# A change to a kernel

A Trainium2 kernel in raw Bass. Each change is traced through the code before it is run; then its result is given, and at the end why.

## The inputs

From the reference program:

~~~python
D_MODEL = 2048
BATCH = 1
SEQ = 256
DEPTH = 2
DEC_BATCH = 1
DEC_SEQ = 512
PAST_LEN = 128
HEAD_DIM = 64
N_HEADS_TOTAL = D_MODEL // HEAD_DIM
H_C = N_HEADS_TOTAL // 4
H_A = (N_HEADS_TOTAL - H_C) // 2
H_B = N_HEADS_TOTAL - H_C - H_A
KV_A = H_A // 4
KV_B = H_B // 4
KV_C = H_C // 4
C_PATTERNS = ((128, 1), (512, 4), (2048, 16))
N_C_GROUPS = len(C_PATTERNS)
D_MIX = (H_A + H_B + H_C) * HEAD_DIM
BLOCK = 128
WIN_A = 128
GRID_W = 64
ROPE_THETA = 10000.0
T5_BUCKETS = 32
T5_MAX_DISTANCE = 1024
N_BIAS_HEADS = H_A + N_C_GROUPS * H_C
RMS_EPS = 1e-6
NEG_INF = -1e30
SPLIT_SIZES = (
    H_A * HEAD_DIM, KV_A * HEAD_DIM, KV_A * HEAD_DIM, H_A * HEAD_DIM,
    H_B * HEAD_DIM, KV_B * HEAD_DIM, KV_B * HEAD_DIM, H_B * HEAD_DIM,
    N_C_GROUPS * H_C * HEAD_DIM, N_C_GROUPS * KV_C * HEAD_DIM, N_C_GROUPS * KV_C * HEAD_DIM, H_C * HEAD_DIM,
)
D_IN_PROJ = sum(SPLIT_SIZES)
kernel_name = "hybrid_parallel_group_encoder"
_drawn_inputs = setup_inputs
def setup_inputs(seed: int = 0) -> dict:
    key = jax.random.key(seed)
    ks = jax.random.split(key, 13)
    f32 = jnp.float32
    return {
        "x_prompt": jax.random.normal(ks[0], (BATCH, SEQ, D_MODEL), f32),
        "x_sample": jax.random.normal(ks[1], (DEC_BATCH, DEC_SEQ, D_MODEL), f32),
        "ln_g": 1.0 + 0.05 * jax.random.normal(ks[2], (DEPTH, D_MODEL), f32),
        "w_in": jax.random.normal(ks[3], (DEPTH, D_MODEL, D_IN_PROJ), f32) * D_MODEL ** -0.5,
        "q_norm_a": 1.0 + 0.05 * jax.random.normal(ks[4], (DEPTH, HEAD_DIM), f32),
        "k_norm_a": 1.0 + 0.05 * jax.random.normal(ks[5], (DEPTH, HEAD_DIM), f32),
        "sink_a": 0.5 * jax.random.normal(ks[6], (DEPTH, H_A), f32),
        "q_norm_b": 1.0 + 0.05 * jax.random.normal(ks[7], (DEPTH, HEAD_DIM), f32),
        "k_norm_b": 1.0 + 0.05 * jax.random.normal(ks[8], (DEPTH, HEAD_DIM), f32),
        "q_norm_c": 1.0 + 0.05 * jax.random.normal(ks[9], (DEPTH, HEAD_DIM), f32),
        "k_norm_c": 1.0 + 0.05 * jax.random.normal(ks[10], (DEPTH, HEAD_DIM), f32),
        "rel_bias": 0.1 * jax.random.normal(ks[11], (T5_BUCKETS, N_BIAS_HEADS), f32),
        "w_out": jax.random.normal(ks[12], (DEPTH, D_MIX, D_MODEL), f32) * D_MIX ** -0.5,
    }
def setup_inputs(seed=0):
    import zlib
    import numpy as np
    out = dict(_drawn_inputs(seed))
    spreads = {}
    factors = {'ln_g': 6.004,
     'q_norm_a': 8.0,
     'k_norm_a': 8.0,
     'sink_a': 8.0,
     'q_norm_b': 8.0,
     'k_norm_b': 8.0,
     'q_norm_c': 8.0,
     'k_norm_c': 8.0,
     'rel_bias': 8.0}
    for name, (base, spread) in spreads.items():
        noise = np.random.default_rng([zlib.crc32(name.encode()), seed]).standard_normal(out[name].shape)
        drawn = base * np.exp(spread * noise) if base else spread * noise
        out[name] = jnp.asarray(drawn.astype(out[name].dtype))
    for name, factor in factors.items():
        out[name] = (out[name] * factor).astype(out[name].dtype)
    return out
~~~

## The kernel

This version passes the check below. Parts that the changes do not touch are left out, as marked.

~~~python
import itertools
import math
from contextlib import ExitStack
import numpy as np
import concourse.bass as bass
from concourse import mybir
F32 = mybir.dt.float32
F32R = mybir.dt.float32r
ALU = mybir.AluOpType
ACT = mybir.ActivationFunctionType
AX_X = mybir.AxisListType.X
P = 128
# ... lines 13 to 15 left out
TOKENS = sum(SEQS)
TT = TOKENS // P
SEQ_TILES = ((0, 2), (2, 6))
DH = 64
H_A, H_B, H_C = 12, 12, 8
KV_A, KV_B, KV_C = 3, 3, 2
# ... lines 22 to 25 left out
CLASSES = 4
PACK = P // CLASSES
# ... lines 28 to 41 left out
NS_IN = (E - GATE_TILES * P) // SLAB
NS_OUT = D // SLAB
NS = NS_IN + NS_OUT
CHUNKS_IN = NS_IN * KC
# ... lines 46 to 95 left out
    at = {}
    for u in itertools.chain(*SLAB_UNITS):
        kind = UNITS[u][0]
        at[u] = count[kind]
# ... lines 100 to 105 left out
    for i, unit in enumerate(SLAB_UNITS[slab]):
# ... lines 107 to 114 left out
    for i, unit in enumerate(SLAB_UNITS[slab]):
# ... lines 116 to 121 left out
    lo, hi = next(x for x in SEQ_TILES if x[0] <= tile < x[1])
# ... lines 123 to 136 left out
    for i, unit in enumerate(SLAB_UNITS[slab]):
# ... lines 138 to 160 left out
    half = BUCKETS // 2
# ... lines 162 to 168 left out
    for kind, (radius, step, dilation) in enumerate(TABLE_REACH):
        tokens = ((TABLE_W[kind] + 1) * TABLE_P[kind] - 1 - np.arange(ROW_LEN[kind])) * step
        seen = (np.abs(tokens) <= radius) & (tokens % dilation == 0)
# ... lines 172 to 178 left out
    row = (pos // GRID_W).astype(np.float32)[:, :, None] * inv
# ... lines 180 to 183 left out
def attention_units():
# ... lines 185 to 187 left out
    quads = [unit("Q", "C", U_QC + g * H_C, U_KC + g * KV_C, U_VC + g * KV_C, j, g, 2 * g, 0, H_A + g * H_C + 4 * j, 0)
             for j in range(KV_C) for g in (1, 2)]
    a = [unit("A", "A", U_QA, U_KA, U_VA, j, 0, 0, 1, 4 * j, 0) for j in range(KV_A)]
    c = [unit("C", "C", U_QC, U_KC, U_VC, j, 0, 1, 1, H_A + 4 * j, (H_A + H_B) // 2) for j in range(KV_C)]
# ... lines 192 to 199 stand in the diff
def packed(unit):
    return unit["kind"] == "Q" and unit["g"] == 2
def unit_items(u):
    return [(u, hp, t) for hp in ((None,) if ATT_UNITS[u]["kind"] == "Q" else (0, 1)) for t in range(TT)]
def attention_items():
    order = [x for u in range(len(ATT_UNITS)) for x in unit_items(u)]
    items, steps = [], []
    for u, hp, t in order:
        unit = ATT_UNITS[u]
        lo, hi = next(x for x in SEQ_TILES if x[0] <= t < x[1])
# ... lines 210 to 217 left out
ITEMS, STEPS = attention_items()
SHIFTED = sorted({x["first"] + j * P for x in STEPS if x["kind"] == "C" and x["first"] % P for j in range(x["tiles"])})
assert SHIFTED == list(range(SHIFTED[0], SHIFTED[-1] + 1, P))
N_ITEMS, N_STEPS = len(ITEMS), len(STEPS)
# ... lines 222 to 227 left out
N_PACKED = sum(packed(x["unit"]) for x in ITEMS)
QUADS = [x for x in ITEMS if x["kind"] == "Q"]
N_PAIRS = sum(x["kind"] in "ABC" for x in ITEMS)
N_QUADS = sum(x["kind"] == "Q" for x in ITEMS)
# ... lines 232 to 236 left out
MIX_GROUPS = ((0, 4), (4, TT))
SUNK = np.cumsum([x["kind"] == "A" for x in STEPS]).tolist()
UNIT_FIRST = [min(i for i, it in enumerate(ITEMS) if it["u"] == u) for u in range(len(ATT_UNITS))]
CHUNK_ORDER = [ATT_UNITS[u]["chunk"] + hp for u in range(len(ATT_UNITS)) if ATT_UNITS[u]["kind"] != "Q" for hp in range(2)]
assert sorted(CHUNK_ORDER) == list(range(KC)) and all(a % 2 == 0 and b == a + 1 for a, b in zip(CHUNK_ORDER[::2], CHUNK_ORDER[1::2]))
TURNED_CHUNKS = [n for n, c in enumerate(CHUNK_ORDER) if c < (H_A + H_B) // 2]
BIAS_SETS = [(u, hp) for u, x in enumerate(ATT_UNITS) if x["kind"] != "B" for hp in ((None,) if x["kind"] == "Q" else (0, 1))]
BIAS_NO = {x: i for i, x in enumerate(BIAS_SETS)}
BIAS_LAST = [max(i for i, st in enumerate(STEPS) if (st["u"], st["hp"]) == x) for x in BIAS_SETS]
BIAS_FIRST_ITEM = [min(i for i, it in enumerate(ITEMS) if (it["u"], it["hp"]) == x) for x in BIAS_SETS]
UNIT_LAST = [max(i for i, st in enumerate(STEPS) if st["u"] == u) for u in range(len(ATT_UNITS))]
S_BANKS = 2
P_SLOTS = 4
P_COLS = 4 * P + 4
PT_BANKS = 2
PT_SLOTS = 4
Q_SLOTS = 4
KV_SLOTS = 2
PART_SLOTS = 8
STAT_SLOTS = 12
KEEP_SLOTS = 2
MIX_SLOTS = 2
GATE_SLOTS = 2
T_LAG = 3
# ... lines 261 to 263 left out
PAIR_LAG = 5
# ... lines 265 to 275 left out
assert N_PAIRS % STAT_SLOTS == 0 and STAT_SLOTS % TT == 0 and (N_PAIRS - N_MERGES) // 2 % TT == 0
# ... lines 277 to 283 stand in the diff
SECTION = [max(j for j in range(i + 1) if j == 0 or features_first(STEPS[j]) != features_first(STEPS[j - 1])) for i in range(N_STEPS)]
QUAD_TURNS = next(i for i, x in enumerate(STEPS) if x["kind"] != "Q") + V_LAG
UNIT_START = [min(i for i, st in enumerate(STEPS) if st["u"] == u) for u in range(len(ATT_UNITS))]
TURNED_UNITS = [u for u, x in enumerate(ATT_UNITS) if x["kind"] in "AB"]
VALUE_PLACE = dict(zip(TURNED_UNITS, (0, 1, 0, 0, 1, 0)))
# ... lines 289 to 310 left out
PER_LOAD = 2
# ... lines 312 to 333 left out
    at, slot = [], 0
# ... lines 335 to 340 left out
        slot = (out + CHUNKS_OUT) % W_RING
# ... lines 342 to 349 left out
        for slot in sorted(POST):
# ... lines 351 to 389 left out
PIECES_BY = piece_schedule()
# ... lines 391 to 400 left out
SPLIT_TURN = {c: turn_of_piece(split_after(c)) + (1 if split_after(c) else 0) for c in range(LEAD, CHUNKS_GATE + LEAD)}
SPLIT_AT = at_turns(SPLIT_TURN.items())
# ... lines 403 to 417 left out
def at_items(turns):
    table = {}
    for what, turn in turns:
        it = next((i for i in range(Q_SLOTS, N_ITEMS) if ITEMS[i - Q_SLOTS]["step"] >= turn), N_ITEMS)
        table.setdefault(it, []).append(what)
    return table
FIRST_LOADS = W_RAW
GATE_LOADS_AT = at_items((m, SPLIT_TURN[PER_LOAD * (m - W_RAW) + PER_LOAD - 1] + 1 if PER_LOAD * (m - W_RAW) + PER_LOAD - 1 >= LEAD else 0)
                         for m in range(W_RAW, CHUNKS_GATE // PER_LOAD + W_RAW))
# ... lines 427 to 435 stand in the diff
    with ExitStack() as ctx:
        def dram(name, shape):
            return nc.dram_tensor(name, shape, F32, kind="Internal").ap()
        def sem(name):
            return ctx.enter_context(nc.semaphore(name))
        heads_t = dram("heads_t", [TT, P, BLOCKS * P])
        keys_t = dram("keys_t", [KHEADS, DH, 2, TT, P])
        v_rows = dram("v_rows", [TOKENS, VHEADS * DH])
        mix_rows = dram("mix_rows", [KC, P, TOKENS])
        w_sums = dram("w_sums", [len(SUMS), KH, P, NH * SLAB])
# ... lines 446 to 452 stand in the diff
            size = 4 * int(np.prod(shape[1:]))
            at = (top[0] + 31) // 32 * 32
            top[0] = at + size
            return nc.alloc_sbuf_tensor_at(name, shape, dtype, offset=at)
        ln_cols = sb("ln_cols", [P, DEPTH * KC])
        half = sb("half", [P, UPS])
        minus_one = sb("minus_one", [P, 2])
        first = (top[0] - ROW_START + 511) // 512 * 512 + ROW_START
        top[0] = first
        act_hi = sb("act_hi", [P, KC, TOKENS], F32R)
        act_lo = sb("act_lo", [P, KC, TOKENS], F32R)
        after = top[0]
        top[0] = first + 4 * TOKENS * (KC // 2)
# ... lines 466 to 471 left out
        top[0] = first + 4 * TOKENS * (KC + KC // 2)
        rows_sb = sb("rows_sb", [N_BIAS, ROWS_ALL])
        assert top[0] <= after
        top[0] = after
# ... lines 476 to 483 left out
        here, top[0] = top[0], top[0] - 4 * (W_RING * SLAB - GATE_SHIFT - GATE_RING * SLAB)
        v_shift = sb("v_shift", [P, KV_C, len(SHIFTED), DH])
        assert top[0] <= here
        top[0] = here
# ... lines 488 to 492 left out
        top[0] = tables
        o_keep1 = sb("o_keep1", [P, TT, 2 * DH])
# ... lines 495 to 501 stand in the diff
        minus_max = sb("minus_max", [P, STAT_SLOTS, 2])
        denom = sb("denom", [P, STAT_SLOTS, 2])
        assert top[0] <= work, (top[0], work)
        top[0] = work
# ... lines 506 to 509 left out
        top[0] = work
# ... lines 511 to 517 left out
        top[0] = heads_end
        sum_in = sb("sum_in", [P, 2, 2, 2, SLAB])
# ... lines 520 to 547 stand in the diff
        pt_lo = sb("pt_lo", [P, 2, 4, 2, P], F32R)
        pt_end = top[0]
        top[0] = pt_end - 4 * Q_SLOTS * 4 * P
        quad_t = sb("quad_t", [P, Q_SLOTS, 4, P], F32R)
        top[0] = pt_end - 4 * Q_SLOTS * 4 * P
        o_keep0 = sb("o_keep0", [P, TT, 2 * DH])
        o_keep = (o_keep0, o_keep1)
        top[0] = pt_at
        prob_t = sb("prob_t", [P, PT_SLOTS, 4 * P])
        top[0] = max(top[0], pt_end)
# ... lines 558 to 560 left out
        top[0] = late
        ln_rows = sb("ln_rows", [DEPTH * KC, P])
        top[0] = late
# ... lines 564 to 566 left out
        bias = (bias0, bias1)
        top[0] = gates_from
        a_part = sb("a_part", [P, A_RING, 2, HALF], F32R)
        ends.append(top[0])
        top[0] = sums_from
# ... lines 572 to 576 left out
        bank = [ctx.enter_context(nc.psum_tensor(f"bank{i}", [P, SLAB], F32)) for i in range(8)]
# ... lines 578 to 580 left out
        o_bank = bank[4:6]
# ... lines 582 to 626 left out
        gate_tanh = sem("gate_tanh")
        gate_chain = sem("gate_chain")
# ... lines 629 to 646 left out
        part_loaded = sem("part_loaded")
        part_stored = [sem(f"part_stored{i}") for i in range(PART_SLOTS)]
# ... lines 649 to 651 left out
        exped = sem("exped")
# ... lines 653 to 655 left out
        pv_done = sem("pv_done")
# ... lines 657 to 664 stand in the diff
        merge_exps = sem("merge_exps")
# ... lines 666 to 673 left out
        v_hi_done = sem("v_hi_done")
# ... lines 675 to 700 left out
        def quad_taken(eng, l, quad):
            item = QUADS[quad]
            if packed(item["unit"]):
# ... lines 704 to 711 stand in the diff
            in_layer = sum(4 if x[1] is None else 2 for x in sets if BIAS_NO[x] <= b)
# ... lines 713 to 860 left out
            w = STEPS[i]["tiles"] * P
# ... lines 862 to 870 left out
            src = pt_bank[(l * N_STEPS + i) % PT_BANKS][:, 0:st["tiles"] * P].rearrange("p (j n) -> p j n", n=P)
            return src, parts[:, a % 2, 0:st["tiles"], st["r"], :]
# ... lines 873 to 877 left out
        def _(sp):
# ... lines 879 to 892 left out
            def store_values(l, s, t):
                sp.wait_ge(acc_copied, (l * NS_IN + s) * TT + t + 1)
                for u, n in V_RUNS[s]:
                    v0 = PLACE[SLAB_UNITS[s][u]]
                    sp.dma_start(v_rows[t * P:(t + 1) * P, v0 * DH:(v0 + n) * DH],
                                 raw[:, t, u * DH:(u + n) * DH]).then_inc(v_stored, 16)
            def stores(l, slot):
                for step, s, t in POST.get(slot, ()):
                    if step == "sums" and V_RUNS[s]:
                        store_values(l, s, t)
                    if step == "store" and HEAD_RUNS[s]:
# ... lines 904 to 906 left out
                        for part, e in itertools.product(range(2), range(2)):
# ... lines 908 to 919 left out
                            if nq < nb:
                                k0 = PLACE[SLAB_UNITS[s][first + nq]]
                                dst = keys_t[k0:k0 + nb - nq, :, part, t, :].rearrange("(b e) p c -> p b e c", e=2)[:, :, e, :]
                                sp.dma_start(dst, turned_from[:, nq // 2:nb // 2, :]).then_inc(heads_stored[i % 2], 16)
            def load_keys(l, u):
                unit = ATT_UNITS[u]
                slot, _ = kv_place(l, u)
                if u >= KV_SLOTS:
                    sp.wait_ge(scored, l * N_STEPS + UNIT_LAST[u - KV_SLOTS] + 1)
# ... lines 929 to 932 left out
# ... lines 933 to 941 stand in the diff
                    sp.wait_ge(pv_done, l * N_STEPS)
                if unit["kind"] == "Q":
# ... lines 944 to 950 stand in the diff
                    rows = slice(SHIFTED[0], SHIFTED[-1] + P)
# ... lines 952 to 974 stand in the diff
                        dst = bias[b % 2][at * PACK:(at + 1) * PACK, 0:2 * w].rearrange("p (s c) -> p s c", s=2)
                        src = bass.AP(bias_rows.tensor, row, [[1, PACK], [ROW_LEN[kind], 2], [1, w]])
                    elif unit["kind"] == "Q":
                        dst = bias[b % 2][:, 2 * h * w:2 * (h + 1) * w].rearrange("p (s c) -> p s c", s=2)
                        src = bass.AP(bias_rows.tensor, row, [[1, P], [ROW_LEN[kind], 2], [1, w]])
                    else:
                        dst = bias[b % 2][:, h * w:(h + 1) * w]
                        src = bass.AP(bias_rows.tensor, row, [[1, P], [1, w]])
                    sp.dma_start(dst, src).then_inc(bias_loaded[b % 2], 16)
# ... lines 984 to 993 left out
            def load_parts(l, mc):
                m = l * MERGES + mc
                if mc == 0:
                    for i in range(PART_SLOTS):
                        sp.wait_ge(part_stored[i], 16 * (l + 1) * (N_QUADS // PART_SLOTS))
# ... lines 999 to 1001 left out
# ... lines 1002 to 1014 stand in the diff
                sp.dma_start(mix_rows[n], mixed_t[:, at % MIX_SLOTS, :]).then_inc(mix_stored[at % MIX_SLOTS], 16)
            def load_mixed(l, n):
# ... lines 1017 to 1019 left out
                sp.dma_start(mixed_in(n, slice(0, TOKENS)), mix_rows[n]).then_inc(mixed_loaded[n // 2], 16)
# ... lines 1021 to 1039 left out
            def store_part(l, it):
                item = ITEMS[it]
                unit = item["unit"]
                q = l * N_QUADS + item["quad_no"]
# ... lines 1044 to 1054 stand in the diff
                for (lo, hi), src in zip(SEQ_TILES, x_slab(l, s, False)):
                    sp.dma_start(x_cols[:, X_PLACE[s], lo:hi, :], src.rearrange("(t p) n -> p t n", p=P)).then_inc(x_loaded[s], 16)
            def load_front():
                for (lo, hi), src in zip(SEQ_TILES, x_slab(0, 0, False)):
                    sp.dma_start(x_cols[:, X_PLACE[0], lo:hi, 0:FRONT], src[:, 0:FRONT].rearrange("(t p) n -> p t n", p=P)).then_inc(x_front, 16)
# ... lines 1060 to 1083 left out
            for l in range(DEPTH):
# ... lines 1085 to 1114 left out
                load_bias(l, 0)
                load_keys(l, 0)
# ... lines 1117 to 1127 stand in the diff
                    for i in PARTS_AT.get(it, ()):
                        store_part(l, i)
                    for u in KEYS_AT.get(it, ()):
# ... lines 1131 to 1138 stand in the diff
                        load_weights(l, CHUNKS_IN // PER_LOAD + m)
                    for q in EARLY_AT.get(it, ()):
# ... lines 1141 to 1177 left out
        def _(pe):
# ... lines 1179 to 1319 left out
                    high, low = (keys[:, part, :, :].rearrange("p t c -> p (t c)")[:, st["first"]:st["first"] + st["tiles"] * P]
                                 for part in range(2))
# ... lines 1322 to 1333 left out
                for j in range(st["tiles"]):
# ... lines 1335 to 1337 left out
            def pv(l, i):
# ... lines 1339 to 1346 left out
                else:
                    q = ITEMS[it]["quad_no"]
# ... lines 1349 to 1358 stand in the diff
                if st["t"] == 0 and st["hp"] != 1 and st["r"] != 1:
                    pe.wait_ge(v_loaded[kv], 16 * times)
# ... lines 1361 to 1377 stand in the diff
                st, item = STEPS[i], ITEMS[STEPS[i]["item"]]
# ... lines 1379 to 1384 left out
                for j in range(st["tiles"]):
                    values = v_split[VALUE_PLACE[st["u"]]][:, st["a"] + j, :]
                    pe.matmul(out, values, pt_hi[:, a % 2, j, :, :], start=(j == 0), stop=False)
                    last = pe.matmul(out, values, pt_lo[:, a % 2, j, :, :], start=False, stop=(j == st["tiles"] - 1))
# ... lines 1389 to 1439 left out
        def _(act):
            def split_hi(l, c):
                n = l * CHUNKS + c
                load, j = divmod(n, PER_LOAD)
                if j == 0:
                    act.wait_ge(w_loaded[load % W_RAW], LOAD_COUNT[load])
                if W_OLD[n] is not None:
                    chunk_used(act, W_OLD[n])
                nc.scalar.copy(w_hi[:, W_AT[n]:W_AT[n] + SLAB], w_raw[:, load % W_RAW, j, :]).then_inc(w_hi_done, 1)
# ... lines 1449 to 1505 left out
            def exp_step(l, i):
# ... lines 1507 to 1509 left out
                if packed(st["unit"]):
                    v = prob[:, n % P_SLOTS, 0:P]
                    nc.scalar.activation(v, v, ACT.Exp).then_inc(exped, 1)
                    return
                if st["kind"] == "Q":
# ... lines 1515 to 1523 stand in the diff
                cols = st["tiles"] * P + (1 if st["kind"] == "A" else 0)
                dst = src = prob[:, n % P_SLOTS, 0:cols]
# ... lines 1526 to 1531 left out
                nc.scalar.activation(dst, src, ACT.Exp, bias=minus_max[:, s, r:r + 1], scale=-1.0,
                                     accum_out=denom[:, s, r:r + 1]).then_inc(exped, 1)
            def pt_copy(l, i):
                if features_first(STEPS[i]):
                    src, dst = turned_views(act, l, i, pt_hi)
                    nc.scalar.copy(dst, src).then_inc(pt_act, 1)
                elif on_act(i):
                    copy_pt(act, nc.scalar.copy, l, i).then_inc(pt_act, 1)
# ... lines 1540 to 1547 stand in the diff
                k = TURNED_UNITS.index(u)
                if ATT_UNITS[u]["kind"] == "B" and ATT_UNITS[u - 1]["kind"] == "C":
# ... lines 1550 to 1552 left out
                if old:
                    act.wait_ge(pv_done, l * N_STEPS + UNIT_LAST[old[-1]] + 1)
                else:
# ... lines 1556 to 1562 stand in the diff
                act.wait_ge(pv_done, l * N_STEPS + i + 1)
# ... lines 1564 to 1567 left out
                nc.scalar.copy(fold[:], user_bank((item["kind"], STEPS[i]["item"]))[DH:P, 0:2 * P]).then_inc(folded, 1)
# ... lines 1569 to 1610 left out
            for l in range(DEPTH):
# ... lines 1612 to 1636 left out
                for i in range(N_LOOP):
                    quads = i < QUAD_TURNS
                    if ends_quad(i - MIX_LAG) and packed(STEPS[i - MIX_LAG]["unit"]):
                        take_packed(l, STEPS[i - MIX_LAG]["item"])
                    if ends_merge(i - KEEP_LAG):
# ... lines 1642 to 1649 stand in the diff
                        exp_step(l, i)
                    if 0 <= i - T_LAG < N_STEPS:
# ... lines 1652 to 1657 stand in the diff
                        gate_tanh_half(l, n, h)
# ... lines 1659 to 1675 left out
        def _(dve):
# ... lines 1677 to 1691 left out
            def split_lo(l, c):
                n = l * CHUNKS + c
                load, j = divmod(n, PER_LOAD)
                dve.wait_ge(w_hi_done, n + 1)
                nc.vector.tensor_tensor(w_lo[:, W_AT[n]:W_AT[n] + SLAB], w_raw[:, load % W_RAW, j, :],
                                        w_hi[:, W_AT[n]:W_AT[n] + SLAB].bitcast(F32), ALU.subtract).then_inc(w_lo_done, 1)
# ... lines 1698 to 1750 left out
            def head_lo(l, s, t):
                dve.wait_ge(turned_hi, HEAD_AT[l, s, t] + 1)
                for src, hi, lo in turned_parts(l, s, t):
                    ins = nc.vector.tensor_tensor(lo, src, hi.bitcast(F32), ALU.subtract)
                ins.then_inc(turned_lo, 1)
            def class_columns(l, i):
                return prob[:, (l * N_STEPS + i) % P_SLOTS, 0:P].rearrange("p (c k) -> p c k", c=CLASSES)
            def packed_minima(l, i, src, table):
                st, item = STEPS[i], ITEMS[STEPS[i]["item"]]
# ... lines 1760 to 1766 stand in the diff
                dve.wait_ge(packed_chain, 3 * p + 1)
                nc.vector.tensor_tensor(v, v, scores[:, :, 1, :], ALU.add).then_inc(packed_chain, 1)
                dve.wait_ge(packed_chain, 3 * p + 2)
# ... lines 1770 to 1780 stand in the diff
                unit, kind, width = st["unit"], st["kind"], st["tiles"] * P
# ... lines 1782 to 1789 stand in the diff
                    table = bias[b % 2]
                    if st["t"] == 0 and st["r"] != 1:
                        bias_in(dve, l, b)
                if kind == "Q":
# ... lines 1794 to 1796 left out
                    if q >= PART_SLOTS:
                        dve.wait_ge(part_stored[q % PART_SLOTS], 16 * (q // PART_SLOTS))
# ... lines 1799 to 1801 left out
                    for h in range(4):
                        last_col = (2 * h + (1 if st["t"] >= SEQ_TILES[1][0] else 0)) * P + P - 1
# ... lines 1804 to 1810 stand in the diff
                stat_free(dve, pair)
                least = minus_max[:, pair % STAT_SLOTS, st["r"]:st["r"] + 1]
                if kind == "B":
                    nc.vector.tensor_reduce(least, src[:, 0:width], AX_X, ALU.min).then_inc(biased, 1)
                    return
                first = 3e38
                if kind == "A":
                    head = l * H_A + unit["bias_head"] + 2 * st["hp"] + st["r"]
# ... lines 1819 to 1833 left out
            def invert(l, i):
                st = STEPS[i]
                pair = l * N_PAIRS + ITEMS[st["item"]]["pair_no"]
                dve.wait_ge(exped, l * N_STEPS + i + 1)
                v = denom[:, pair % STAT_SLOTS, st["r"]:st["r"] + 1]
                nc.vector.reciprocal(v, v).then_inc(recips, 1)
            def values_lo(l, u):
# ... lines 1841 to 1847 stand in the diff
# ... lines 1848 to 1850 left out
                if a == 0:
                    for j in range(PART_SLOTS):
                        dve.wait_ge(part_stored[j], 16 * (l + 1) * (N_QUADS // PART_SLOTS))
# ... lines 1854 to 1856 left out
                for r in range(2):
                    cols = slice(r * P, (r + 1) * P)
                    ins = nc.vector.tensor_tensor(mixed_t[r * DH:(r + 1) * DH, at % MIX_SLOTS, t * P:(t + 1) * P],
                                                  bank_of[0:DH, cols], fold[:, cols], ALU.add)
                ins.then_inc(mixed, 1)
# ... lines 1862 to 1872 stand in the diff
                    dve.wait_ge(merged, 2 * m)
                nc.vector.tensor_tensor(merge_min[:], part_min[0], part_min[1],
# ... lines 1875 to 1878 left out
                for g in range(2):
                    ins = nc.vector.tensor_tensor(merge_w[:, g * TT:(g + 1) * TT, :], merge_min[:],
# ... lines 1881 to 1966 left out
            for l in range(DEPTH):
# ... lines 1968 to 1995 left out
# ... lines 1996 to 2002 stand in the diff
# ... lines 2003 to 2007 left out
                    if not quads:
                        for c in SPLIT_AT.get(i, ()):
                            split_lo(l, CHUNKS_IN + c)
# ... lines 2011 to 2019 stand in the diff
# ... lines 2020 to 2049 left out
        def _(pool):
# ... lines 2051 to 2095 left out
                v = prob[:, n % P_SLOTS, 0:st["tiles"] * P]
# ... lines 2097 to 2115 left out
            def merge_back(l, mc, stage):
# ... lines 2117 to 2127 left out
                nc.gpsimd.tensor_tensor(views[0], views[0], views[1], ALU.add).then_inc(merge_parts, 1)
            for l in range(DEPTH):
                norm_rstd(l)
                pool.wait_ge(gains_scaled, l + 1)
                for slot in range(CHUNKS_IN):
                    for step, s, t in POST.get(slot, ()):
                        if step == "sums" and HEAD_RUNS[s]:
                            head_rstd(l, s, t)
# ... lines 2136 to 2143 stand in the diff
                    for mc, stage in merge_turns(i, PARTS_TURN, 2):
# ... lines 2145 to 2188 left out
~~~

## The check

Each version is built for the chip and then run in the instruction-level simulator with its race detector on. The run must end, and the outputs must be finite and agree with the reference within bounds. A version can fail by a data race, a semaphore race, a deadlock, NaN or inf, wrong values, a read of memory that it has not written, or a refusal by the build. The simulator fills memory that was never written with NaN and refuses most reads of bytes that still belong to an earlier tile.

## Change 1, to the kernel above

~~~diff
--- before.py
+++ after.py
@@ -192,8 +192,7 @@
     b = [unit("B", "B", U_QB, U_KB, U_VB, j, 0, None, 3, 0, H_A // 2) for j in range(KV_B)]
     return quads + a + c + b
 ATT_UNITS = attention_units()
-PART = 2 * DH + 4
-ROW = DH + 2
+SUM_AT, MIN_AT, ROW = DH, DH + 1, DH + 2
 C_REACH = C_PATTERNS[0][0] // 2
 C_KEYS = P + 2 * C_REACH
 assert C_KEYS % P == 0 and all((hi - lo) * P >= C_KEYS for lo, hi in SEQ_TILES)
@@ -277,7 +276,7 @@
 def features_first(st):
     return st["kind"] in "AB"
 def on_act(step):
-    return step % 2 == 1
+    return step % 2 == 1 or packed(STEPS[step]["unit"])
 ACT_COPIES = np.cumsum([features_first(x) or on_act(i) for i, x in enumerate(STEPS)]).tolist()
 DVE_COPIES = np.cumsum([features_first(x) or not on_act(i) for i, x in enumerate(STEPS)]).tolist()
 NORMED = np.cumsum([features_first(x) for x in STEPS]).tolist()
@@ -427,9 +426,12 @@
 MIX_STORES_AT = at_items((n, PRODUCT_TURN[n] + 2) for n in range(GATE_TILES))
 PARTS_AT = at_items((i, x["step"] + MIX_LAG) for i, x in enumerate(ITEMS) if x["kind"] == "Q")
 KEYS_AT = at_items((u, UNIT_LAST[u - KV_SLOTS] + 1) for u in range(KV_SLOTS, len(ATT_UNITS)))
-VALUES_IN_AT = at_items((u, UNIT_LAST[u - KV_SLOTS] + PAIR_LAG + 1) for u in range(KV_SLOTS, len(ATT_UNITS)))
+VALUES_IN_AT = at_items((u, UNIT_LAST[u - KV_SLOTS] + PAIR_LAG + 1) for u in range(KV_SLOTS, len(ATT_UNITS)) if not packed(ATT_UNITS[u]))
+BLOCKS_AT = at_items(((u, c), (UNIT_LAST[u - KV_SLOTS] + PAIR_LAG if u >= KV_SLOTS else 0) + c)
+                     for u, x in enumerate(ATT_UNITS) if packed(x) for c in range(CLASSES))
 MERGE_IN_AT = at_items((mc, end - 2 * TT + 1 + PAIR_LAG + 1 if mc == 0 else MERGE_END[mc - 1] + OWN_TURN + 2) for mc, end in enumerate(MERGE_END))
-BIASES_AT = at_items((b, BIAS_LAST[b - 2] + 1) for b in range(2, len(BIAS_SETS)))
+BIASES_AT = at_items(((b, heads), BIAS_LAST[b - 2] + 1 + (1 + heads[0] if BIAS_SETS[b][1] is None else 0))
+                     for b in range(2, len(BIAS_SETS)) for heads in (((0,), (1,), (2,), (3,)) if BIAS_SETS[b][1] is None else ((0, 1),)))
 EARLY_AT = at_items((q, EARLY_TURN) for q in range(A_EARLY))
 def build(nc, x_prompt, x_sample, ln_g, w_in, q_norm_a, k_norm_a, sink_a, q_norm_b, k_norm_b,
           q_norm_c, k_norm_c, rel_bias, w_out, selector, rope, identity, y_prompt, y_sample):
@@ -446,7 +448,7 @@
         x_mid = dram("x_mid", [TOKENS, D])
         rstd_rows = dram("rstd_rows", [TOKENS])
         bias_rows = dram("bias_rows", [N_BIAS, ROWS_ALL])
-        part_rows = dram("part_rows", [TOKENS, KV_C, 2, PART])
+        part_rows = dram("part_rows", [TOKENS, KV_C, 4, ROW])
         part_classes = dram("part_classes", [KV_C, TT, 4, P, ROW])
         top = [nc.sbuf_base]
         def sb(name, shape, dtype=F32):
@@ -495,7 +497,9 @@
         top[0] -= 4 * TT * 2 * DH
         v_split1 = sb("v_split1", [P, TT, 2 * DH], F32R)
         top[0] -= 4 * TT * 2 * DH
-        blocks1 = sb("blocks1", [P, TT // 2, CLASSES, DH])
+        blocks1 = sb("blocks1", [P, TT // 2, CLASSES, DH + 1])
+        top[0] -= 4 * (TT // 2) * CLASSES * (DH + 1)
+        top[0] += 4 * TT * 2 * DH
         merge_min = sb("merge_min", [P, TT, 2])
         merge_w = sb("merge_w", [P, 3 * TT, 2])
         merge_d = sb("merge_d", [P, 3 * TT, 2])
@@ -520,28 +524,25 @@
         sum_out = sb("sum_out", [P, len(SUMS), SLAB])
         ends.append(top[0])
         top[0] = work
-        part_out = sb("part_out", [P, PART_SLOTS, 2, PART])
+        part_out = sb("part_out", [P, PART_SLOTS, 4, ROW])
         top[0] = work
         mixed_t = sb("mixed_t", [P, MIX_SLOTS, TOKENS])
-        part_in0 = sb("part_in0", [P, TT, PART])
-        part_stat1 = sb("part_stat1", [P, TT, PART - 2 * DH])
+        part_in0 = sb("part_in0", [P, TT, 2, ROW])
         fold = sb("fold", [DH, 2 * P])
         tanh_t = sb("tanh_t", [P, HALF])
         top[0] = max(top[0], heads_from)
         q_t = sb("q_t", [P, Q_SLOTS, 2, P], F32R)
         k_t = sb("k_t", [P, KV_SLOTS, 2, TT, P], F32R)
-        v_t = sb("v_t", [P, KV_SLOTS, TT, DH])
+        v_t = sb("v_t", [P, KV_SLOTS, TT, DH + 1])
         v_split0 = sb("v_split0", [P, TT, 2 * DH], F32R)
         v_split = (v_split0, v_split1)
         top[0] -= 4 * TT * 2 * DH
-        blocks0 = sb("blocks0", [P, TT // 2, CLASSES, DH])
+        blocks0 = sb("blocks0", [P, TT // 2, CLASSES, DH + 1])
         blocks = (blocks0, blocks1)
-        top[0] -= 4 * TT * 2 * DH
-        part_in1 = sb("part_in1", [P, TT, 2 * DH])
-        class_rows = part_in0.rearrange("p t (r n) -> p t r n", n=ROW)
-        part_heads = (class_rows[:, :, :, 0:DH], part_in1.rearrange("p t (r d) -> p t r d", d=DH))
-        part_min = (class_rows[:, :, :, DH], part_stat1[:, :, 0:2])
-        part_sum = (class_rows[:, :, :, DH + 1], part_stat1[:, :, 2:4])
+        top[0] -= 4 * (TT // 2) * CLASSES * (DH + 1)
+        part_in1 = sb("part_in1", [P, TT, 2, ROW])
+        part_in = (part_in0, part_in1)
+        part_heads, part_sum, part_min = ([x[:, :, :, at] for x in part_in] for at in (slice(0, DH), SUM_AT, MIN_AT))
         prob = sb("prob", [P, P_SLOTS, P_COLS])
         pt_at = top[0]
         pt_hi = sb("pt_hi", [P, 2, 4, 2, P], F32R)
@@ -657,8 +658,8 @@
         part_taken = sem("part_taken")
         packed_taken = sem("packed_taken")
         packed_chain = sem("packed_chain")
-        packed_summed = sem("packed_summed")
-        blocks_zeroed = sem("blocks_zeroed")
+        blocks_cleared = sem("blocks_cleared")
+        ones_set = sem("ones_set")
         blocks_loaded = sem("blocks_loaded")
         merge_mins = sem("merge_mins")
         merge_args = sem("merge_args")
@@ -704,8 +705,6 @@
                 eng.wait_ge(packed_taken, l * N_PACKED + item["packed_no"] + 1)
             else:
                 eng.wait_ge(part_taken, l * (N_QUADS - N_PACKED) + item["open_no"] + 1)
-        def packed_part(slot):
-            return part_out[:, slot, :, :].rearrange("p h n -> p (h n)").rearrange("p (c n) -> p c n", n=ROW)
         def bias_in(eng, l, b):
             sets = [x for x in BIAS_SETS if BIAS_NO[x] % 2 == b % 2]
             each_layer = sum(4 if x[1] is None else 2 for x in sets)
@@ -933,9 +932,6 @@
             def load_values(l, u):
                 unit = ATT_UNITS[u]
                 slot, _ = kv_place(l, u)
-                if packed(unit):
-                    load_blocks(l, u)
-                    return
                 if u >= KV_SLOTS:
                     sp.wait_ge(pv_done, l * N_STEPS + UNIT_LAST[u - KV_SLOTS] + 1)
                 elif l > 0:
@@ -944,7 +940,7 @@
                     sp.wait_ge(v_stored, 16 * (l * V_STORES + V_BEFORE_LAST))
                 else:
                     sp.wait_ge(v_stored, 16 * V_STORES * (l + 1))
-                sp.dma_start(v_t[:, slot, :, :],
+                sp.dma_start(v_t[:, slot, :, 0:DH],
                              v_rows[:, unit["v"] * DH:(unit["v"] + 1) * DH].rearrange("(t p) n -> p t n", p=P))\
                     .then_inc(v_loaded[slot], 16)
                 if unit["kind"] == "C":
@@ -952,23 +948,23 @@
                     sp.dma_start(v_shift[:, unit["j"], :, :],
                                  v_rows[rows, unit["v"] * DH:(unit["v"] + 1) * DH].rearrange("(t p) n -> p t n", p=P))\
                         .then_inc(shifted_loaded[unit["j"]], 16)
-            def load_blocks(l, u):
+            def load_blocks(l, u, c):
                 unit = ATT_UNITS[u]
-                sp.wait_ge(blocks_zeroed, 2 * (l + 1))
+                sp.wait_ge(ones_set, 2 * CLASSES * (l + 1))
                 if u >= KV_SLOTS:
                     sp.wait_ge(pv_done, l * N_STEPS + UNIT_LAST[u - KV_SLOTS] + 1)
                 sp.wait_ge(v_stored, 16 * (l * V_STORES + V_BEFORE_LAST))
                 rows = v_rows[:, unit["v"] * DH:(unit["v"] + 1) * DH].rearrange("(h t m c) n -> h c m t n", h=2, t=TT // 2, c=CLASSES)
-                for half, c in itertools.product(range(2), range(CLASSES)):
-                    sp.dma_start(blocks[half][c * PACK:(c + 1) * PACK, :, c, :], rows[half, c]).then_inc(blocks_loaded, 16)
-            def load_bias(l, b):
+                for half in range(2):
+                    sp.dma_start(blocks[half][c * PACK:(c + 1) * PACK, :, c, 0:DH], rows[half, c]).then_inc(blocks_loaded, 16)
+            def load_bias(l, b, heads=range(4)):
                 u, hp = BIAS_SETS[b]
                 unit = ATT_UNITS[u]
                 if b >= 2:
                     sp.wait_ge(biased, l * N_STEPS + BIAS_LAST[b - 2] + 1)
                 kind = unit["table"]
                 w = TABLE_COLS[kind]
-                for h in range(4 if hp is None else 2):
+                for h in heads if hp is None else range(2):
                     row = (unit["bias_head"] + (h if hp is None else 2 * hp + h)) * ROWS_ALL + ROW_AT[kind]
                     if packed(unit):
                         at = h % 2 * 2 + h // 2
@@ -1002,13 +998,12 @@
                 if mc == 0:
                     sp.wait_ge(pv_done, l * N_STEPS + PAIRS[N_TURNED // 2 - 1]["step"] + 1)
                 j, hp = first["unit"]["j"], first["hp"]
-                src = part_rows[:, j, hp, :].rearrange("(t p) n -> p t n", p=P)
-                sp.dma_start(part_stat1[:], src[:, :, 2 * DH:PART]).then_inc(part_loaded, 16)
                 for lo, hi in SEQ_TILES:
                     for e, r in itertools.product(range(hi - lo), range(2)):
                         rows = part_classes[j, lo + e, 2 * r + hp].rearrange("(t p) n -> p t n", t=hi - lo)
-                        sp.dma_start(class_rows[e:P:hi - lo, lo:hi, r, :], rows).then_inc(part_loaded, 16)
-                sp.dma_start(part_in1[:], src[:, :, 0:2 * DH]).then_inc(part_loaded, 16)
+                        sp.dma_start(part_in0[e:P:hi - lo, lo:hi, r, :], rows).then_inc(part_loaded, 16)
+                sp.dma_start(part_in1.rearrange("p t r n -> p t (r n)"),
+                             part_rows[:, j, 2 * hp:2 * hp + 2, :].rearrange("(t p) r n -> p t (r n)", p=P)).then_inc(part_loaded, 16)
             def store_mixed(l, n):
                 at = l * KC + n
                 sp.wait_ge(gated, 2 * (at + 1))
@@ -1044,11 +1039,10 @@
                 quad_taken(sp, l, item["quad_no"])
                 first, step = token_order(item["t"], True)
                 if packed(unit):
-                    sp.wait_ge(packed_summed, l * N_PACKED + item["packed_no"] + 1)
                     dst = part_classes[unit["j"], item["t"]].rearrange("h (m c) n -> (h m) (c n)", c=CLASSES)
                 else:
-                    row = KV_C * 2 * PART
-                    dst = bass.AP(part_rows.tensor, first * row + unit["j"] * 2 * PART, [[step * row, P], [1, 2 * PART]])
+                    row = KV_C * 4 * ROW
+                    dst = bass.AP(part_rows.tensor, first * row + unit["j"] * 4 * ROW, [[step * row, P], [1, 4 * ROW]])
                 sp.dma_start(dst, part_out[:, q % PART_SLOTS, :, :].rearrange("p h n -> p (h n)"))\
                     .then_inc(part_stored[q % PART_SLOTS], 16)
             def load_x(l, s):
@@ -1117,11 +1111,10 @@
                 for it in range(Q_SLOTS):
                     load_item(l, it)
                 load_values(l, 0)
+                for t in range(TT):
+                    store_values(l, NS_IN - 1, t)
                 load_keys(l, 1)
                 load_bias(l, 1)
-                load_values(l, 1)
-                for t in range(TT):
-                    store_values(l, NS_IN - 1, t)
                 for it in range(Q_SLOTS, N_ITEMS + 1):
                     if it < N_ITEMS:
                         load_item(l, it)
@@ -1131,8 +1124,10 @@
                         load_keys(l, u)
                     for u in VALUES_IN_AT.get(it, ()):
                         load_values(l, u)
-                    for b in BIASES_AT.get(it, ()):
-                        load_bias(l, b)
+                    for u, c in BLOCKS_AT.get(it, ()):
+                        load_blocks(l, u, c)
+                    for b, heads in BIASES_AT.get(it, ()):
+                        load_bias(l, b, heads)
                     for mc in MERGE_IN_AT.get(it, ()):
                         load_parts(l, mc)
                     for m in GATE_LOADS_AT.get(it, ()):
@@ -1349,10 +1344,11 @@
                     o = o_bank[q % 2]
                     if q >= 2:
                         quad_taken(pe, l, q - 2)
+                pe.wait_ge(ones_set, 2 * CLASSES * (l + 1))
                 if packed(st["unit"]):
                     pe.wait_ge(blocks_loaded, 16 * 2 * CLASSES * (l * KV_C + st["unit"]["j"] + 1))
                     half, at = divmod(st["t"], TT // 2)
-                    pe.matmul(o[:, 0:CLASSES * DH], prob_t[:, n % PT_SLOTS, 0:P],
+                    pe.matmul(o[:, 0:CLASSES * (DH + 1)], prob_t[:, n % PT_SLOTS, 0:P],
                               blocks[half][:, at, :, :].rearrange("p c d -> p (c d)"), start=True, stop=True).then_inc(pv_done, 1)
                     return
                 kv, times = values_place(l, st["u"])
@@ -1361,17 +1357,17 @@
                 values = v_t[:, kv, :, :]
                 for j in range(st["tiles"]):
                     if st["kind"] == "Q":
-                        head, kt, first, end = j, st["a"], True, True
-                        tile = values[:, kt, :]
+                        out, first, end = o[:, j * (DH + 1):(j + 1) * (DH + 1)], True, True
+                        tile = values[:, st["a"], :]
                     else:
-                        head, first, end = st["r"], j == 0, j == st["tiles"] - 1
+                        out, first, end = o[:, st["r"] * DH:(st["r"] + 1) * DH], j == 0, j == st["tiles"] - 1
                         at = st["first"] + j * P
                         if at % P:
                             pe.wait_ge(shifted_loaded[st["unit"]["j"]], 16 * (l + 1))
                             tile = v_shift[:, st["unit"]["j"], SHIFTED.index(at), :]
                         else:
-                            tile = values[:, at // P, :]
-                    last = pe.matmul(o[:, head * DH:(head + 1) * DH], prob_t[:, n % PT_SLOTS, j * P:(j + 1) * P],
+                            tile = values[:, at // P, 0:DH]
+                    last = pe.matmul(out, prob_t[:, n % PT_SLOTS, j * P:(j + 1) * P],
                                      tile, start=first, stop=end)
                 last.then_inc(pv_done, 1)
             def pair_pv(l, i):
@@ -1515,9 +1511,7 @@
                     q = (l * N_QUADS + ITEMS[st["item"]]["quad_no"]) % PART_SLOTS
                     for h in range(4):
                         v = prob[:, n % P_SLOTS, h * P:(h + 1) * P]
-                        at = 2 * DH + h % 2
-                        ins = nc.scalar.activation(v, v, ACT.Exp, bias=part_out[:, q, h // 2, at:at + 1], scale=-1.0,
-                                                   accum_out=part_out[:, q, h // 2, at + 2:at + 3])
+                        ins = nc.scalar.activation(v, v, ACT.Exp, bias=part_out[:, q, h, MIN_AT:MIN_AT + 1], scale=-1.0)
                     ins.then_inc(exped, 1)
                     return
                 pair = l * N_PAIRS + ITEMS[st["item"]]["pair_no"]
@@ -1540,8 +1534,9 @@
             def take_packed(l, it):
                 item = ITEMS[it]
                 act.wait_ge(pv_done, l * N_STEPS + item["step"] + 1)
-                nc.scalar.copy(packed_part((l * N_QUADS + item["quad_no"]) % PART_SLOTS)[:, :, 0:DH],
-                               o_bank[item["quad_no"] % 2][:, 0:CLASSES * DH].rearrange("p (c n) -> p c n", n=DH)).then_inc(packed_taken, 1)
+                nc.scalar.copy(part_out[:, (l * N_QUADS + item["quad_no"]) % PART_SLOTS, :, 0:DH + 1],
+                               o_bank[item["quad_no"] % 2][:, 0:CLASSES * (DH + 1)].rearrange("p (c n) -> p c n", n=DH + 1))\
+                    .then_inc(packed_taken, 1)
             def values_hi(l, u):
                 kv, times = values_place(l, u)
                 act.wait_ge(v_loaded[kv], 16 * times)
@@ -1556,7 +1551,7 @@
                     act.wait_ge(pv_done, l * N_STEPS + QUADS[-1]["step"] + 1)
                 if VALUE_PLACE[u] == 1:
                     act.wait_ge(mix_turned, (l if k < KV_A else l + 1) * MERGES * len(MIX_GROUPS))
-                nc.scalar.copy(v_split[VALUE_PLACE[u]][:, :, 0:DH], v_t[:, kv, :, :]).then_inc(v_hi_done, 1)
+                nc.scalar.copy(v_split[VALUE_PLACE[u]][:, :, 0:DH], v_t[:, kv, :, 0:DH]).then_inc(v_hi_done, 1)
             def fold_pair(l, i):
                 item = ITEMS[STEPS[i]["item"]]
                 n = l * N_TURNED + item["turned_no"]
@@ -1642,8 +1637,9 @@
                         keep(l, STEPS[i - KEEP_LAG]["item"])
                     if ends_pair(i - FOLD_LAG):
                         fold_pair(l, i - FOLD_LAG)
-                    for c in SPLIT_AT.get(i, ()):
-                        split_hi(l, CHUNKS_IN + c)
+                    if i == 0 or not quads:
+                        for c in SPLIT_AT.get(i, ()):
+                            split_hi(l, CHUNKS_IN + c)
                     if i in VALUES_AT:
                         values_hi(l, VALUES_AT[i])
                     if not quads and i < N_STEPS:
@@ -1652,6 +1648,9 @@
                         pt_copy(l, i - T_LAG)
                     if quads:
                         exp_step(l, i)
+                    if quads and i > 0:
+                        for c in SPLIT_AT.get(i, ()):
+                            split_hi(l, CHUNKS_IN + c)
                     for mc, _ in merge_turns(i, EXP_TURN):
                         merge_exp(l, mc)
                     for n, h in TANH_AT.get(i, ()):
@@ -1760,7 +1759,7 @@
                 p = l * N_PACKED + item["packed_no"]
                 scores = src[:, 0:2 * P].rearrange("p (c x k) -> p c x k", c=CLASSES, x=2)
                 v = class_columns(l, i)
-                least = packed_part((l * N_QUADS + item["quad_no"]) % PART_SLOTS)[:, :, DH]
+                least = part_out[:, (l * N_QUADS + item["quad_no"]) % PART_SLOTS, :, MIN_AT]
                 last_col = ((1 if st["t"] >= SEQ_TILES[1][0] else 0) + 1) * PACK - 1
                 nc.vector.tensor_tensor(v, scores[:, :, 0, :], bass.AP(table, last_col, [[BIAS_COLS, P], [0, CLASSES], [-1, PACK]]),
                                         ALU.add).then_inc(packed_chain, 1)
@@ -1770,11 +1769,6 @@
                 nc.vector.tensor_reduce(least, v, AX_X, ALU.min).then_inc(packed_chain, 1)
                 dve.wait_ge(packed_chain, 3 * p + 3)
                 nc.vector.tensor_tensor(v, least.unsqueeze(2).broadcast_to([P, CLASSES, PACK]), v, ALU.subtract).then_inc(biased, 1)
-            def packed_sums(l, i):
-                item = ITEMS[STEPS[i]["item"]]
-                dve.wait_ge(exped, l * N_STEPS + i + 1)
-                nc.vector.tensor_reduce(packed_part((l * N_QUADS + item["quad_no"]) % PART_SLOTS)[:, :, DH + 1], class_columns(l, i),
-                                        AX_X, ALU.add).then_inc(packed_summed, 1)
             def find_minima(l, i):
                 st = STEPS[i]
                 n = l * N_STEPS + i
@@ -1782,8 +1776,6 @@
                 dve.wait_ge(scored, n + 1)
                 if i >= P_SLOTS:
                     dve.wait_ge(p_turned, n - P_SLOTS + 1)
-                    if packed(STEPS[i - P_SLOTS]["unit"]):
-                        dve.wait_ge(packed_summed, l * N_PACKED + ITEMS[STEPS[i - P_SLOTS]["item"]]["packed_no"] + 1)
                 src = s_bank[n % S_BANKS]
                 if kind != "B":
                     b = BIAS_NO[st["u"], st["hp"]]
@@ -1804,7 +1796,7 @@
                         ins = nc.vector.tensor_tensor_reduce(
                             prob[:, n % P_SLOTS, h * P:(h + 1) * P], src[:, h * P:(h + 1) * P],
                             bass.AP(table, last_col, [[BIAS_COLS, P], [-1, P]]), 1.0, 3e38, ALU.add, ALU.min,
-                            part_out[:, q % PART_SLOTS, h // 2, 2 * DH + h % 2:2 * DH + h % 2 + 1])
+                            part_out[:, q % PART_SLOTS, h, MIN_AT:MIN_AT + 1])
                     ins.then_inc(biased, 1)
                     return
                 pair = l * N_PAIRS + ITEMS[st["item"]]["pair_no"]
@@ -1841,7 +1833,7 @@
                 kv, _ = values_place(l, u)
                 dve.wait_ge(v_hi_done, l * len(TURNED_UNITS) + TURNED_UNITS.index(u) + 1)
                 place = v_split[VALUE_PLACE[u]]
-                nc.vector.tensor_tensor(place[:, :, DH:2 * DH], v_t[:, kv, :, :], place[:, :, 0:DH].bitcast(F32),
+                nc.vector.tensor_tensor(place[:, :, DH:2 * DH], v_t[:, kv, :, 0:DH], place[:, :, 0:DH].bitcast(F32),
                                         ALU.subtract).then_inc(v_lo_done, 1)
             def add_folded(l, i):
                 item = ITEMS[STEPS[i]["item"]]
@@ -1862,11 +1854,11 @@
             def take_part(l, it):
                 q = l * N_QUADS + ITEMS[it]["quad_no"]
                 dve.wait_ge(pv_done, l * N_STEPS + ITEMS[it]["step"] + 1)
-                nc.vector.tensor_copy(part_out[:, q % PART_SLOTS, :, 0:2 * DH],
-                                      o_bank[ITEMS[it]["quad_no"] % 2][:, 0:4 * DH].rearrange("p (h n) -> p h n", h=2)).then_inc(part_taken, 1)
+                nc.vector.tensor_copy(part_out[:, q % PART_SLOTS, :, 0:DH + 1],
+                                      o_bank[ITEMS[it]["quad_no"] % 2][:, 0:4 * (DH + 1)].rearrange("p (h n) -> p h n", h=4)).then_inc(part_taken, 1)
             def merge_minima(l, mc):
                 m, pair = l * MERGES + mc, PAIRS[N_TURNED // 2 + mc * TT]["pair_no"]
-                dve.wait_ge(part_loaded, 16 * (2 + 2 * TT) * (m + 1))
+                dve.wait_ge(part_loaded, 16 * (1 + 2 * TT) * (m + 1))
                 dve.wait_ge(biased, l * N_STEPS + MERGE_END[mc] + 1)
                 own = minus_max[:, pair % STAT_SLOTS:pair % STAT_SLOTS + TT, :]
                 if m > 0:
@@ -1996,7 +1988,7 @@
                 heads_in_dram(dve, l)
                 for i in range(N_LOOP):
                     quads = i < QUAD_TURNS
-                    if quads:
+                    if i == 0:
                         for c in SPLIT_AT.get(i, ()):
                             split_lo(l, CHUNKS_IN + c)
                     if ends_quad(i - MIX_LAG) and not packed(STEPS[i - MIX_LAG]["unit"]):
@@ -2011,9 +2003,10 @@
                     if i in VALUES_AT:
                         values_lo(l, VALUES_AT[i])
                     if quads and i >= T_LAG:
-                        if packed(STEPS[i - T_LAG]["unit"]):
-                            packed_sums(l, i - T_LAG)
                         pt_copy(l, i - T_LAG)
+                    if quads and i > 0:
+                        for c in SPLIT_AT.get(i, ()):
+                            split_lo(l, CHUNKS_IN + c)
                     for mc, _ in merge_turns(i, MIN_TURN):
                         merge_minima(l, mc)
                     for mc, _ in merge_turns(i, WEIGHT_TURN):
@@ -2136,8 +2129,13 @@
                         if step == "scale" and HEAD_RUNS[s]:
                             gain(l, s, t)
                 heads_in_dram(pool, l)
+                nc.gpsimd.memset(v_t[:, :, :, DH:DH + 1], 1.0)
                 for values in blocks:
-                    nc.gpsimd.memset(values[:], 0.0).then_inc(blocks_zeroed, 1)
+                    nc.gpsimd.memset(values[:], 0.0).then_inc(blocks_cleared, 1)
+                pool.wait_ge(blocks_cleared, 2 * (l + 1))
+                for values, c in itertools.product(blocks, range(CLASSES)):
+                    nc.gpsimd.memset(values[c * PACK:(c + 1) * PACK, :, c, DH:DH + 1], 1.0).then_inc(ones_set, 1)
+                pool.wait_ge(ones_set, 2 * CLASSES * (l + 1))
                 for i in range(N_LOOP):
                     if 0 <= i - NORM_LAG < N_STEPS and features_first(STEPS[i - NORM_LAG]):
                         normalise(l, i - NORM_LAG)
~~~

### Trace

1. Hunks in order.
- Constants: `PART` goes; `SUM_AT, MIN_AT, ROW` = 64, 65, 66.
- `on_act` takes every packed step.
- `VALUES_IN_AT` drops packed units. `BLOCKS_AT` spreads block loads by class and `BIASES_AT` spreads quad biases by head.
- `part_rows` becomes [TOKENS, 2, 4, 66].
- SBUF: `blocks0/1`, `v_t`, `part_in0/1` and `part_out`.
- Semaphores: `blocks_cleared` and `ones_set` replace `packed_summed` and `blocks_zeroed`.
- SP: value, block, bias and part loads, part stores, and the position of the last value stores.
- PE: PV gains a ones column.
- ACT: exp loses `accum_out`; `take_packed` takes 65 columns; splits move.
- DVE: `packed_sums` goes, the minimum columns and `take_part` change, the part count is 13, splits move.
- Pool: memsets of ones.

2. Do the overlays still fit? `blocks1` is 3*4*65*4 = 3120 bytes, over `v_split1`'s 3072. The top goes back 3120 and forward 3072, so `merge_min` (6*2*4 = 48 bytes) lies exactly on the last 48 bytes of `blocks1`. `merge_min` is written in `merge_minima`, after `part_loaded`. Those loads follow SP's waits on `part_stored` and on `pv_done` of a turned step, and both come after the last packed PV. In layer 1 the Pool memset follows `heads_in_dram`, downstream of all of layer 0's attention. The two lifetimes are separate.

3. The `blocks0` side: `v_split0` starts at X and the top returns to X. `blocks0` is X..X+3120 and the top returns to X. `part_in1` is 6*2*66*4 = 3168, so `prob` begins at or after X+3168. Nothing live is overlapped. `part_in0` is 3168, as 6*132*4 was. `v_t` grows from 3072 to 3120 bytes. Growth in this chain is under two hundred bytes; the total cannot be formed because lines are left out.

4. Who writes the ones in `v_t`? `nc.gpsimd.memset(v_t[:, :, :, DH:DH + 1], 1.0)` has no increment. Later Pool memsets carry `ones_set`, 8 per layer, and PE waits `2 * CLASSES * (l + 1)` = 8. Each Q7 core goes through its instructions in order, and an instruction completes only when all eight cores are done (the Trainium skill's GPSIMD Engine Reference). So a complete later memset implies the earlier one. SP writes only `0:DH`, disjoint bytes, so no order is needed between the two writers.

5. Can that memset hit live bytes? `raw` is still read by the last `store_values`. The old code loaded `v_t` slot 0 and `k_t` slot 1 before those stores, and the zeroing of `blocks0` followed `heads_in_dram(pool, l)`. `v_t` lies between `k_t` and `blocks0`, so `raw` cannot lie there, and the head buffers are covered by the same Pool wait. The body of that helper is left out.

6. Block ones: zero everything, wait `blocks_cleared >= 2(l+1)`, then write ones on partitions 32c..32c+31, column 64 of class c. SP's loads wait for all eight `ones_set` before writing `0:DH`. The Pool WAW across instructions is fenced.

7. PV values. Packed: moving operand 4*65 = 260 columns, under 512 and inside one bank. Output class c has its sum at c*65+64, and ACT copies that to `part_out[.., c, 0:65]`; the minimum is at 65. Zeros outside the class make each sum a class sum. Open: heads at j*65, each a lone start/stop matmul. The second start clears bits, not data, and none of them accumulates (the Trainium skill, PSUM). C pairs keep `0:DH` tiles and 64-column outputs.

8. Layout in DRAM: head h sits at h*66. The load takes heads 2hp and 2hp+1, matching r = h % 2. Classes use 2r+hp against bias placement `h % 2 * 2 + h // 2`; these agree. Sum and minimum views use `SUM_AT` and `MIN_AT` for both parts. DMAs per merge: 2*6 class loads plus 1 = 13, and the wait is `16 * (1 + 2 * TT)`. Equal.

9. Removed waits. `prob` reuse was guarded by `packed_summed` because DVE read it late; now only PE reads it, and `p_turned` remains. `store_part` needs the sum and values from ACT (`packed_taken`) and the minimum from DVE, which ACT's exp had awaited through the biased chain. For open quads DVE writes both. Nothing is left unguarded.

10. Block loads in time. Quad units have 6 steps: unit 1 is 6..11, unit 3 is 18..23. Unit 1 loads at items 4..7. Unit 3: turns 11+5+c = 16..19, so items 20..23. Item 23's load reuses the slot of item 19, hence scoring 19. PV of 18 is issued V_LAG turns later, beyond `T_LAG` = 3, so at turn 22 or after. No cycle. Unit 3's loads wait `pv_done` for step 11. Counts: 8 at unit 1 and 16 at unit 3, and the second group cannot begin before the first is consumed.

11. `v_stored` in `load_blocks`: can last-slab increments satisfy the `V_BEFORE_LAST` wait? SP has already made that wait in `load_values(l, 0)`, before those stores are issued, so the needed stores are known complete. Unit 3 had this same sequence before.

12. Bias: b=2 waits on biased 6, with turns 7..10 → items 11..14, needed at step 12. Item 14 needs scoring 10. b=3: turns 13..16 → items 17..20, needed at 18; item 20 needs 16. b=4 comes at item 22 in one call of two heads. Each set still issues 4 or 2 DMAs, so `bias_in` holds.

13. Copies: `on_act` true for 6..11 and 18..23. `ACT_COPIES` and `DVE_COPIES` are built from the same function, so cumulative waits follow. DVE's `pt_copy` and PE's waits are left out.

14. Splits: in turn i, ACT does exp(i), then split_hi; DVE split_lo waits for it. exp(i) needs DVE's minima of turn i. If minima came after the split there would be a cycle; the call is in left-out lines, and 2003 to 2007 stand before `pt_copy` and the new split. Turn 0 keeps the early split. `SPLIT_TURN` is one turn after the freeing piece, with LEAD chunks of slack. No printed line shows PE needing a chunk within its own split turn.

15. Operand checks: the changed APs are fp32 and 4-byte aligned. Pool touches only SBUF. Memset partition starts are 0, 32, 64, 96. `part_in1` "(r n)" is contiguous on both sides. The generator names resolve.

16. Weighing: no printed line yields a fault. The riskiest new access is PE's read of the `v_t` ones column, closed by `pe.wait_ge(ones_set, 2 * CLASSES * (l + 1))`. Next is the `merge_min` overlap, closed by the part-load chain. What remains is a space assertion or a split-order cycle in unseen lines. The forecast is a pass.

Verdict before the run: it passes the check (chance of passing: 80 in 100).

### Result

The version passed the check. It also gave the right result on a Trainium2 chip.

## Why change 1 passed

A near version failed with a data race:

~~~text
RaceCondition: Serialization hazard (Pool instruction with Q7 core 0 writing SBUF partitions 32-47 then Pool instruction with Q7 core 2 writing SBUF partitions 32-47): the earlier instruction is Pool instruction #194 and engine Pool is only synchronized with Pool instructions through #188 when the current instruction issues; two Q7 cores both reading, or both writing, the same 16 SBUF partitions at the same time can corrupt data and hang the Pool engine (seen on trn2 hardware). Make the Pool engine wait for the earlier instruction's completion before it issues the current one.
Earlier instruction:
[cut]
~~~

From that version to this one:

~~~diff
--- before.py
+++ after.py
@@ -951,5 +951,5 @@
             def load_blocks(l, u, c):
                 unit = ATT_UNITS[u]
-                sp.wait_ge(ones_set, l + 1)
+                sp.wait_ge(ones_set, 2 * CLASSES * (l + 1))
                 if u >= KV_SLOTS:
                     sp.wait_ge(pv_done, l * N_STEPS + UNIT_LAST[u - KV_SLOTS] + 1)
@@ -1345,5 +1345,5 @@
                     if q >= 2:
                         quad_taken(pe, l, q - 2)
-                pe.wait_ge(ones_set, l + 1)
+                pe.wait_ge(ones_set, 2 * CLASSES * (l + 1))
                 if packed(st["unit"]):
                     pe.wait_ge(blocks_loaded, 16 * 2 * CLASSES * (l * KV_C + st["unit"]["j"] + 1))
@@ -2135,6 +2135,6 @@
                 pool.wait_ge(blocks_cleared, 2 * (l + 1))
                 for values, c in itertools.product(blocks, range(CLASSES)):
-                    ins = nc.gpsimd.memset(values[c * PACK:(c + 1) * PACK, :, c, DH:DH + 1], 1.0)
-                ins.then_inc(ones_set, 1)
+                    nc.gpsimd.memset(values[c * PACK:(c + 1) * PACK, :, c, DH:DH + 1], 1.0).then_inc(ones_set, 1)
+                pool.wait_ge(ones_set, 2 * CLASSES * (l + 1))
                 for i in range(N_LOOP):
                     if 0 <= i - NORM_LAG < N_STEPS and features_first(STEPS[i - NORM_LAG]):
~~~

The easiest place to break was the change of core map on Pool. `nc.gpsimd.memset(values[c * PACK:(c + 1) * PACK, :, c, DH:DH + 1], 1.0)` starts at partition 0, 32, 64 or 96. Cores count from the operand's start, so with `c` = 1 core 0 writes partitions 32-47, which core 2 writes in an operand starting at 0.

The rule, stated by the message: where two cores would both read, or both write, the same 16 partitions, Pool must wait for the earlier instruction's completion before it issues the later one. The message names partitions and not bytes. Two waits supply this. `pool.wait_ge(blocks_cleared, 2 * (l + 1))` fences the full clears from the ones. `pool.wait_ge(ones_set, 2 * CLASSES * (l + 1))` fences all eight ones memsets from the loop's Pool work.

The near version had the first wait but not the second, and incremented `ones_set` only on the last memset. Its message gives core 0, then core 2, on partitions 32-47, with Pool synchronised only through #188 while the earlier write is #194. That fits a `c` = 1 memset, likely followed by a loop instruction starting at partition 0; the later one is not named. The waits in SP and PE rose from `l + 1` to 8 per layer to match. Before the change both block memsets covered the whole tile from partition 0, so their core maps agreed.

The trace in hindsight. Step 6 came nearest: it closed the clears against the ones with `blocks_cleared`. Step 15 listed the starts 0, 32, 64 and 96. Neither drew the shifted core map from them, and the new Pool wait on `ones_set` was never quoted, though it separates the ones from the loop. Step 16 ranked PE's read highest instead.
Recounted, the overlay of 48 bytes, the 13 part loads, eight `ones_set` increments and the items 20 to 23 hold.
Steps 3 (space), 5 (`raw`), 10 (`V_LAG`), 13 and 14 (order of minima and splits) rested partly on left-out lines. The pass settles the doubts about space and deadlock for this build and simulation.

To carry over. When a change adds Pool instructions whose operands start at a partition other than 0, map cores from each operand's start and check for a Pool wait on completion both before and after them, wherever a neighbouring Pool instruction gives the same 16 partitions to another core.
